# A change to a kernel

A Trainium2 kernel in Tile for eight cores. Each change is traced through the code before it is run; then its result is given, and at the end why.

## The inputs

From the reference program:

~~~python
D_MODEL = 1024
BATCH = 1
SEQ = 512
DEPTH = 1
GDN_HEADS = 8
GDN_HEAD_DIM = 128
GDN_WIDTH = GDN_HEADS * GDN_HEAD_DIM
GDN_CONV = 4
GDN_CHUNK = 64
SC_WIDTH = D_MODEL
SC_CONV = 3
N_EXPERTS = 32
TOP_K = 4
D_FF = D_MODEL
SWIGLU_LIMIT = 7.0
SWIGLU_ALPHA = 1.702
MOE_BLOCK = 128
NORM_EPS = 1e-6
IN_SPLITS = (3 * GDN_WIDTH, GDN_WIDTH, GDN_HEADS, GDN_HEADS, SC_WIDTH, SC_WIDTH, SC_WIDTH, D_MODEL, D_MODEL)
D_IN = 4 * GDN_WIDTH + 2 * GDN_HEADS + 3 * SC_WIDTH + 2 * D_MODEL
kernel_name = 'hybrid_gdn_shortconv_moe_block'
_drawn_inputs = setup_float32
def setup_float32(seed: int = 0) -> dict:
    key = jax.random.key(0)
    ks = jax.random.split(key, 20)
    f32 = jnp.float32
    L = DEPTH
    def nrm(k, shape, fan_in):
        return jax.random.normal(k, shape, f32) * (fan_in ** -0.5)
    def gain(k, shape):
        return 1.0 + 0.02 * jax.random.normal(k, shape, f32)
    def small(k, shape):
        return 0.01 * jax.random.normal(k, shape, f32)
    dt = jnp.exp(jax.random.uniform(ks[6], (L, GDN_HEADS), f32, math.log(1e-3), math.log(1e-1)))
    return {
        'x': jax.random.normal(ks[0], (BATCH, SEQ, D_MODEL), f32),
        'norm_mix_g': gain(ks[1], (L, D_MODEL)),
        'w_in': nrm(ks[2], (L, D_MODEL, D_IN), D_MODEL),
        'gdn_conv_w': nrm(ks[3], (L, GDN_CONV, 3 * GDN_WIDTH), GDN_CONV),
        'gdn_A_log': jnp.log(jax.random.uniform(ks[4], (L, GDN_HEADS), f32, 1.0, 16.0)),
        'gdn_dt_bias': dt + jnp.log(-jnp.expm1(-dt)),
        'gdn_norm_g': gain(ks[5], (L, GDN_HEAD_DIM)),
        'w_o_gdn': nrm(ks[7], (L, GDN_WIDTH, D_MODEL), GDN_WIDTH),
        'sconv_w': nrm(ks[8], (L, SC_CONV, SC_WIDTH), SC_CONV),
        'w_o_sconv': nrm(ks[9], (L, SC_WIDTH, D_MODEL), SC_WIDTH),
        'w_mix_out': nrm(ks[10], (L, D_MODEL, D_MODEL), D_MODEL),
        'norm_ffn_g': gain(ks[11], (L, D_MODEL)),
        'w_router': nrm(ks[12], (L, D_MODEL, N_EXPERTS), D_MODEL),
        'b_router': small(ks[13], (L, N_EXPERTS)),
        'w_gate_up': nrm(ks[14], (L, N_EXPERTS, D_MODEL, 2 * D_FF), D_MODEL),
        'b_gate_up': small(ks[15], (L, N_EXPERTS, 2 * D_FF)),
        'w_down': nrm(ks[16], (L, N_EXPERTS, D_FF, D_MODEL), D_FF),
        'b_down': small(ks[17], (L, N_EXPERTS, D_MODEL)),
        'norm_final_g': gain(ks[18], (D_MODEL,)),
    }
def setup_float32(seed=0):
    import zlib
    import numpy as np
    out = dict(_drawn_inputs(seed))
    spreads = {}
    factors = {'b_gate_up': 8.0, 'b_down': 8.0, 'norm_final_g': 2.911}
    for name, (base, spread) in spreads.items():
        noise = np.random.default_rng([zlib.crc32(name.encode()), seed]).standard_normal(out[name].shape)
        drawn = base * np.exp(spread * noise) if base else spread * noise
        out[name] = __import__('jax').numpy.asarray(drawn.astype(out[name].dtype))
    for name, factor in factors.items():
        out[name] = (out[name] * factor).astype(out[name].dtype)
    return out
def setup_inputs():
    return {k: jnp.asarray(v).astype(jnp.bfloat16) for k, v in setup_float32(0).items()}
~~~

## The kernel

This version passes the check below. Parts that the changes do not touch are left out, as marked.

~~~python
from contextlib import ExitStack
import concourse.bass as bass
import concourse.tile as tile
from concourse import mybir
AX = ("core_a", "core_b", "hbm")
F32 = mybir.dt.float32
F16 = mybir.dt.float16
BF = mybir.dt.bfloat16
I32 = mybir.dt.int32
ALU = mybir.AluOpType
ACTF = mybir.ActivationFunctionType
GROUPS = [list(range(8))]
CAP = 96
N1 = 20
N2 = 8
DEP = mybir.DependencyInfo(mybir.DependencyClass.Sync, mybir.DependencyReason.DATA)
NWARM = 18
NEG = -30000.0
EPS = 1e-6
def input_shard_spec():
    return {
        "gdn_A_log": (None, AX),
        "gdn_dt_bias": (None, AX),
        "sconv_w": (None, None, AX),
        "w_o_gdn": (None, None, AX),
        "w_o_sconv": (None, None, AX),
        "w_gate_up": (None, AX, None, None),
        "b_gate_up": (None, AX, None),
        "w_down": (None, AX, None, None),
    }
def kernel(tc, ins, outs):
    nc = tc.nc
    V, A, P, T, SP = nc.vector, nc.scalar, nc.gpsimd, nc.tensor, nc.sync
    ET = mybir.EngineType
# ... lines 35 to 38 left out
    with ExitStack() as st:
        cst = st.enter_context(tc.sbuf_pool(name="cst", bufs=1))
        per = st.enter_context(tc.sbuf_pool(name="per", bufs=1))
        tmp = st.enter_context(tc.sbuf_pool(name="tmp", bufs=2))
        wch2 = []
        wch1 = st.enter_context(tc.sbuf_pool(name="wch1", bufs=N1))
        g1 = ExitStack()
        wp = g1.enter_context(tc.sbuf_pool(name="wp", bufs=1))
        mx = g1.enter_context(tc.sbuf_pool(name="mx", bufs=1))
        ps = st.enter_context(tc.psum_pool(name="ps", bufs=8))
        def bank(shape, dtype=F32, name="pb"):
            return ps.tile(shape, dtype, tag="bank", name=name)
        sco = per.tile([128, 2, 8, 512], F16, name="sco")
        scall, oall = sco[:, 0], sco[:, 1]
        mrgT = per.tile([128, 8, 64], F16, name="mrgT")
        xpk = per.tile([64, 1024], F16, name="xpk")
        wpk = per.tile([64, 32], F16, name="wpk")
        xall = per.tile([128, 4, 1024], F16, name="xall")
        wall = per.tile([128, 4, 32], F16, name="wall")
        pall = sco[:, 0].bitcast(BF)
        fall = sco[:, 1].bitcast(BF)
        coll = st.enter_context(tc.collective(
            replica_groups=GROUPS, sems=9,
            shared_outs=[sco[:], mrgT[:], xall[:], wall[:]]))
        st.enter_context(tc.manual_schedule(engines={ET.PE, ET.Activation, ET.DVE, ET.SP}))
        def xchg(i, dst, src, **kw):
            inc = coll.remote_dma_broadcast_einops(dst, src, remote_sem=coll.sems[i], **kw)
            coll.wait_inc(coll.sems[i], inc, acquire=[dst])
        rows = cst.tile([32, 128], BF, name="rows")
        rows2 = cst.tile([64, 128], BF, name="rows2")
        warm = tmp.tile([128, 512], BF, name="warm", bufs=1)
# ... lines 70 to 72 left out
        for t in range(4):
            xt = mx.tile([128, 1024], BF, name=f"xin{t}", tag="xr", bufs=4)
            SP.dma_start(out=xt[:], in_=x_d[t * 128:(t + 1) * 128, :])
            xin.append(xt)
        dums = cst.tile([128, 1], F32, name="dums")
        V.memset(dums[:], 0.0)
        dumo = cst.tile([128, 1], F32, name="dumo")
        A.activation(dumo[:], dums[:], ACTF.Softplus)
        al = cst.tile([128, 2], BF, name="al")
        rowg = cst.tile([8, 128], BF, name="rowg")
        SP.dma_start(out=rowg[:], in_=ins["norm_mix_g"][0].rearrange("(k p) -> k p", p=128))
        offs = dict(q=0, k=1024, v=2048, z=3072, xs=4112, gb=5136, gc=6160, gA=7184, gB=8208)
        wb = {}
        def load_w(n):
            wb[n] = wp.tile([128, 8, 128], BF, name=f"w_{n}", tag="wblk", bufs=11)
            SP.dma_start(out=wb[n][:], in_=w_in[:, bass.ds(pid * 128 + offs[n], 128)].rearrange("(k p) c -> p k c", p=128))
        load_w("k")
        wab = wp.tile([128, 8, 2, 8], BF, name="wab")
# ... lines 91 to 101 left out
        xown = per.tile([64, 1024], BF, name="xown")
        SP.dma_start(out=xown[:], in_=x_d[bass.ds(pid * 64, 64), :])
        wr = per.tile([128, 8, 32], BF, name="wr")
        SP.dma_start(out=wr[:], in_=ins["w_router"][0].rearrange("(k p) c -> p k c", p=128))
        brt = per.tile([64, 32], BF, name="brt")
        SP.dma_start(out=brt[:], in_=ins["b_router"][0:1].to_broadcast([64, 32]))
        wog = wp.tile([128, 8, 128], BF, name="wog")
        wos = wp.tile([128, 8, 128], BF, name="wos")
        SP.dma_start(out=wos[:], in_=ins["w_o_sconv"][0].rearrange("(k p) c -> p k c", p=128))
        SP.dma_start(out=wog[:], in_=ins["w_o_gdn"][0].rearrange("(k p) c -> p k c", p=128))
        g3 = per.tile([128, 512], BF, name="g3")
        bdn = per.tile([64, 512], BF, name="bdn")
        chunks, cdma = {}, []
        order = [(0, j) for j in range(8)]
        for e in range(4):
            order += [(e + 1, j) for j in range(8) if e < 3] + [(e, 8 + j) for j in range(4)]
        def load_chunk(pool, i, on=None):
            e, j = order[i]
            if j < 8:
                c = pool.tile([128, 2048], BF, name=f"wgu{e}_{j}", tag="wch")
                d = SP.dma_start(out=c[:], in_=ins["w_gate_up"][0, e, j * 128:(j + 1) * 128, :])
            else:
                c = pool.tile([128, 2, 1024], BF, name=f"wdn{e}_{j}", tag="wch")
                d = SP.dma_start(out=c[:], in_=ins["w_down"][0, e].rearrange("(k p) c -> p k c", p=128)[:, 2 * (j - 8):2 * (j - 8) + 2, :])
            chunks[(e, j)] = c
            cdma.append(d)
            gate(d, cdma[-4] if len(cdma) > 3 else None)
            gate(d, on)
        nload = [0]
        def load(n, on=None):
            for _ in range(n):
                i = nload[0]
                nload[0] += 1
                load_chunk(wch1 if i < N1 or (i - N1) % (N1 + N2) >= N2 else wch2[0], i, on)
        def gate(d, on):
            if on is not None:
                tc.add_manual_dep(d.ins, on.ins.name, DEP)
        def diag(dtype, name, n=128, val=1.0):
            t = cst.tile([n, n], dtype, name=name)
            P.memset(t[:], 0.0)
            P.affine_select(out=t[:], in_=t[:], compare_op=ALU.not_equal, fill=val, base=0,
                            pattern=[[-1, n]], channel_multiplier=1)
            return t
        idf = diag(F32, "idf")
        triu = cst.tile([128, 128], F32, name="triu")
# ... lines 147 to 149 left out
        ioh = cst.tile([128, CAP], F16, name="ioh")
        P.iota(ioh[:], pattern=[[1, CAP]], base=1, channel_multiplier=0, allow_small_or_imprecise_dtypes=True)
        pwc = cst.tile([128, 4, 4], F32, name="pwc")
        for i, v in enumerate([-0.5, -1.0, 0.5, 2.718281828459045]):
            V.memset(pwc[:, i], v)
        onesf = cst.tile([128, 128], F32, name="onesf")
        V.memset(onesf[:], 1.0)
        onesh = cst.tile([128, 128], BF, name="onesh")
        V.memset(onesh[:], 1.0)
        idh = cst.tile([128, 128], F16, name="idh")
        V.tensor_copy(idh[:], idf[:])
        idb = cst.tile([128, 128], BF, name="idb")
        V.tensor_copy(idb[:], idf[:])
        tris = cst.tile([128, 128], BF, name="tris")
        V.tensor_sub(tris[:], triu[:], idf[:])
        id4 = mx.tile([128, 4, 128], F16, name="id4")
        mT4 = mx.tile([128, 4, 128], BF, name="mT4", tag="c5")
        blk4 = mx.tile([128, 4, 128], F16, name="blk4", tag="c7")
        off4 = mx.tile([128, 4, 128], F16, name="off4", tag="c8")
# ... lines 169 to 171 left out
        V.scalar_tensor_tensor(off4[:, 0], in0=tris[:], scalar=-1.0, in1=blk4[:, 0], op0=ALU.mult, op1=ALU.subtract)
        V.tensor_scalar(mT4[:, 0], triu[:], -1.0, -NEG, op0=ALU.add, op1=ALU.mult)
        for t_, s_ in ((id4, idh[:]), (mT4, mT4[:, 0]), (blk4, blk4[:, 0]), (off4, off4[:, 0])):
            for c in range(0 if t_ is id4 else 1, 4):
                P.tensor_copy(t_[:, c], s_)
        wu_p = bank([128, 512], name="wu_p")
        for i in range(NWARM):
            T.matmul(wu_p[:], lhsT=warm[:, 0:128], rhs=warm[:], start=True, stop=True)
        g_p = bank([128, 8], BF, name="g_p")
        T.transpose(g_p[:], rowg[:], idb[:8, :8])
        gcol = cst.tile([128, 8], F32, name="gcol")
        colv = cst.tile([128, 32], F32, name="colv")
        rT_p = []
        def load_colv_pe():
            rT_p.append(bank([128, 32], BF, name="rT_p"))
            T.transpose(rT_p[0][:], rows[:], idb[:32, :32])
        dgs = {}
        def build_dg(eng, n, taps, col0, step):
            t = mx.tile([128, 4, 128], F16, name=f"dg_{n}", tag=dict(k="c2", v="c3", q="c4", s="c13")[n])
            for j in range(taps):
                eng.tensor_scalar(t[:, j], idh[:], colv[:, col0 + step * j:col0 + step * j + 1], None, op0=ALU.mult)
            dgs[n] = t
        def powr(dst, src, which):
            n = src.shape[1]
            P.tensor_tensor(dst, src, pwc[:src.shape[0], which, 0:n], op=ALU.pow)
        ssx = cst.tile([128, 4], F32, name="ssx")
        ssx2 = cst.tile([128, 1], F32, name="ssx2")
        rx = cst.tile([128, 4], F32, name="rx")
        dgx = mx.tile([128, 4, 128], F16, name="dgx", tag="c1")
        junk = mx.tile([128, 1024], BF, name="junk", tag="jA")
        junk2 = mx.tile([128, 1024], BF, name="junk2", tag="jB")
        xT = mx.tile([128, 8, 512], F16, name="xT")
        pv = V.partition_id()
        wabs = cst.tile([128, 8, 2], BF, name="wabs")
        for j in range(2):
            t = 2 * j
            A.activation(junk[:], xin[t][:], ACTF.Square, accum_out=ssx[:, t:t + 1])
            w = 1024 if j == 0 else 512
            V.scalar_tensor_tensor(junk2[:, 0:w], in0=xin[t + 1][:, 0:w], scalar=1.0, in1=xin[t + 1][:, 0:w], op0=ALU.mult, op1=ALU.mult, accum_out=ssx[:, t + 1:t + 2])
            if j == 1:
                A.activation(junk[:, 0:512], xin[3][:, 512:1024], ACTF.Square, accum_out=ssx2[:])
                V.tensor_add(ssx[:, 3:4], ssx[:, 3:4], ssx2[:])
            V.tensor_scalar(ssx[:, t:t + 2], ssx[:, t:t + 2], 1.0 / 1024, EPS, op0=ALU.mult, op1=ALU.add)
            powr(rx[:, t:t + 2], ssx[:, t:t + 2], 0)
        V.tensor_copy(gcol[:], g_p[:])
# ... lines 217 to 219 left out
        def warmup(n):
            wu = bank([128, 512], name="wu_p")
            for _ in range(n):
                T.matmul(wu[:], lhsT=warm[:, 0:128], rhs=warm[:], start=True, stop=True)
        for j in range(2):
            for kb in range(4):
                pt = bank([128, 2, 256], name="xT_p")
                for ki in range(2):
                    k = 2 * kb + ki
                    for ti in range(2):
                        T.matmul(pt[:, ki, ti * 128:(ti + 1) * 128], lhsT=xin[2 * j + ti][:, k * 128:(k + 1) * 128], rhs=dgx[:, 2 * j + ti], start=True, stop=True)
                k = 2 * kb
                A.activation(xT[:, k, j * 256:(j + 1) * 256], pt[:, 0], ACTF.Copy, scale=gcol[:, k:k + 1])
                V.tensor_scalar(xT[:, k + 1, j * 256:(j + 1) * 256], pt[:, 1], gcol[:, k + 1:k + 2], None, op0=ALU.mult)
        alf = cst.tile([128, 2], F32, name="alf")
        V.tensor_copy(alf[:], al[:])
        neA = cst.tile([128, 1], F32, name="neA")
        P.tensor_tensor(neA[:], pwc[:, 3, 0:1], alf[:, 0:1], op=ALU.pow)
        V.tensor_scalar(neA[:], neA[:], -1.0, None, op0=ALU.mult)
        def proj(n):
            p = bank([128, 512], name=f"p_{n}")
            for k in range(8):
                T.matmul(p[:], lhsT=wb[n][:, k], rhs=xT[:, k], start=(k == 0), stop=(k == 7))
            return p
        def conv(n, taps, src):
            p = bank([128, 512], name=f"c_{n}")
            for j in range(taps):
                T.matmul(p[:], lhsT=dgs[n][:, j], rhs=src[:, j:j + 512], start=(j == 0), stop=(j == taps - 1))
            return p
        def t4(name, tag=None, bufs=None):
            return mx.tile([128, 4, 128], F16, name=name, tag=tag or name, bufs=bufs)
        def pads(n, w):
            pr = mx.tile([128, 516], F16, name=f"pr_{n}", tag=f"pr_{n}")
            P.memset(pr[:, 0:w], 0.0)
            return pr
# ... lines 255 to 260 left out
        spl = cst.tile([128, 4], F32, name="spl")
        A.activation(spl[:], ab_p[:, :, 0], ACTF.Softplus, bias=alf[:, 1:2])
        tb = cst.tile([128, 4], F32, name="tb")
        A.activation(tb[:], ab_p[:, :, 1], ACTF.Tanh, scale=0.5)
        load_colv_pe()
        pk = proj("k")
        gg = cst.tile([128, 4], F32, name="gg")
        V.tensor_scalar(gg[:], spl[:], neA[:], None, op0=ALU.mult)
        tgs = mx.tile([128, 4, 128], F32, name="tgs", tag="jB")
# ... lines 270 to 273 left out
        beta = cst.tile([128, 4], F32, name="beta")
        V.tensor_scalar(beta[:], tb[:], 0.5, 0.5, op0=ALU.mult, op1=ALU.add)
        A.activation(prk[:, 3:515], pk[:], ACTF.Copy)
        gc_p = bank([128, 4], name="gc_p")
        T.matmul(gc_p[:], lhsT=triu[:], rhs=gg[:], start=True, stop=True)
        gb_p = bank([128, 4, 128], name="gb_p")
        for c in range(4):
            T.matmul(gb_p[:, c], lhsT=onesf[:], rhs=tgs[:, c], start=True, stop=True)
        ngc = cst.tile([128, 4], F32, name="ngc")
        V.tensor_scalar(ngc[:], gc_p[:], -1.0, None, op0=ALU.mult)
        dT = mx.tile([128, 4, 128], F32, name="dT", tag="jA")
        V.tensor_add(dT[:], gb_p[:], mT4[:])
        ekd = cst.tile([128, 4], F32, name="ekd")
# ... lines 287 to 291 left out
        def silu2(n, cp):
            th = tmp.tile([128, 512], F16, name=f"th_{n}", tag="th", bufs=1)
            A.activation(th[:], cp[:], ACTF.Tanh, scale=0.5)
            s = mx.tile([128, 512], F16, name=f"s_{n}", tag=dict(k="c11", v="c12").get(n, f"s_{n}"))
            V.scalar_tensor_tensor(s[:], in0=th[:], scalar=1.0, in1=cp[:], op0=ALU.add, op1=ALU.mult)
            return s
        DT = t4("DT", "c6")
        egb = mx.tile([128, 4, 128], F16, name="egb")
# ... lines 300 to 303 left out
        P.tensor_tensor(DTa[:], DT[:], blk4[:], op=ALU.mult)
        A.activation(prv[:, 3:515], pvv[:], ACTF.Copy)
        sqk = tmp.tile([128, 512], BF, name="sqk", tag="sq", bufs=1)
        V.tensor_mul(sqk[:], kT[:], kT[:])
        ss_p = bank([128, 8], name="ss_p")
        def ssum(i, s):
            for c in range(4):
                T.matmul(ss_p[:, i * 4 + c:i * 4 + c + 1], lhsT=s[:, c * 128:(c + 1) * 128], rhs=onesh[:, 0:1], start=True, stop=True)
        kk_p = bank([128, 4, 128], name="kk_p")
        for c in range(4):
            cs = slice(c * 128, (c + 1) * 128)
            T.matmul(kk_p[:, c], lhsT=kT[:, cs], rhs=kT[:, cs], start=True, stop=True)
        ssum(0, sqk)
        cv = conv("v", 4, prv)
        ka = cst.tile([128, 4], F32, name="ka")
        V.tensor_scalar(ka[:], ss_p[:, 0:4], 4 * EPS, None, op0=ALU.add)
        rk2 = cst.tile([128, 4], F32, name="rk2")
        V.reciprocal(rk2[:], ka[:])
        vs = cst.tile([128, 4], F32, name="vs")
        powr(vs[:], ka[:], 2)
        V.tensor_mul(rk2[:], rk2[:], beta[:])
        AT = t4("AT0", "c16")
        for c in range(4):
            V.scalar_tensor_tensor(AT[:, c], in0=kk_p[:, c], scalar=rk2[:, c:c + 1], in1=DTa[:, c], op0=ALU.mult, op1=ALU.mult)
        TT = t4("TT0", "TT", 2)
# ... lines 329 to 332 left out
        PT = t4("PT", "c15")
        V.tensor_mul(PT[:], kk_p[:], DTb[:])
        NT = t4("NT", "c14")
        P.tensor_tensor(NT[:], PT[:], off4[:], op=ALU.mult)
        wmix = []
        def load_wmix(k0, k1):
            for k in range(k0, k1):
                w_ = wp.tile([128, 1024], BF, name=f"wmix{k}", tag="wblk", bufs=11)
                d = SP.dma_start(out=w_[:], in_=ins["w_mix_out"][0][k * 128:(k + 1) * 128, :])
                cdma.append(d)
                gate(d, cdma[-4])
                wmix.append(w_)
# ... lines 345 to 348 left out
        def fill(n=1):
            for _ in range(n):
                if fills:
                    fills.pop(0)()
        fv = {}
        def fproj(n, fin):
            def step(i):
                def f():
                    if i == 0:
                        fv["p_" + n] = bank([128, 512], name=f"p_{n}")
                    for k in (2 * i, 2 * i + 1):
                        T.matmul(fv["p_" + n][:], lhsT=wb[n][:, k], rhs=xT[:, k], start=(k == 0), stop=(k == 7))
                    if i == 3:
                        fin(fv["p_" + n])
                return f
            for i in range(4):
                fills.append(step(i))
        def evac_to(n, func=None, scale=1.0):
            def fin(p):
                t = mx.tile([128, 512], F16, name=f"e_{n}", tag=dict(xs="zs", gb="c10").get(n, f"e_{n}"))
                fv[n + "_i"] = A.activation(t[:], p[:], func or ACTF.Copy, scale=scale)
                fv[n] = t
            return fin
        fproj("xs", evac_to("xs"))
        def fin_gc(p):
            V.tensor_mul(prs[:, 2:514], p[:], fv["xs"][:])
        fproj("gc", fin_gc)
        ghalf = cst.tile([128, 1], F32, name="ghalf")
        V.tensor_scalar(ghalf[:], colv[:, 23:24], 0.5, None, op0=ALU.mult)
        def f_xo():
            xo_p = bank([128, 8, 64], BF, name="xo_p")
            for k in range(8):
                T.transpose(xo_p[:, k], xown[:, k * 128:(k + 1) * 128], idb[:64, :64])
            A.activation(xoT[:], xo_p[:], ACTF.Copy)
        xoT = mx.tile([128, 8, 64], F32, name="xoT", tag="jB")
        fproj("gb", evac_to("gb"))
        build_dg(V, "s", 3, 20, 1)
        def f_conv():
            scp = conv("s", 3, prs)
            sc = mx.tile([128, 512], F16, name="sc", tag="sc")
            d = V.tensor_mul(sc[:], scp[:], fv["gb"][:])
            load(1, d)
            xchg(0, scall, sc[:], repeat="R p f -> S p R f")
        fills.append(f_conv)
        def fin_z(p):
            t = mx.tile([128, 512], F16, name="e_z", tag="c9")
            A.activation(t[:], p[:], ACTF.Tanh, scale=0.5)
            zs = mx.tile([128, 512], F16, name="zs", tag="zs")
            V.scalar_tensor_tensor(zs[:], in0=t[:], scalar=1.0, in1=p[:], op0=ALU.add, op1=ALU.mult)
            fv["zs"] = zs
# ... lines 399 to 402 left out
        def tr4(src, name):
            p = bank([128, 4, 128], F16, name=name)
            for c in range(4):
                T.transpose(p[:, c], src[:, c], idh[:])
            return p
        def mm4(lhs, rhs, name):
            p = bank([128, 4, 128], name=name)
            for c in range(4):
                T.matmul(p[:, c], lhsT=lhs[:, c], rhs=rhs[:, c], start=True, stop=True)
            return p
        def addmm(lhs, rhs, add, name):
            p = bank([128, 4, 128], name=name + "p")
            t = t4(name, name[:2], 2 if name[:2] == "TT" else None)
            for c in range(4):
                T.matmul(p[:, c], lhsT=lhs[:, c], rhs=rhs[:, c], start=True, stop=(c < 2))
                if c >= 2:
                    T.matmul(p[:, c], lhsT=idh[:], rhs=add[:, c], start=False, stop=True)
            V.tensor_add(t[:, 0:2], p[:, 0:2], add[:, 0:2])
            A.activation(t[:, 2:4], p[:, 2:4], ACTF.Copy)
            return t
# ... lines 423 to 431 left out
        egc = cst.tile([128, 4], F32, name="egc")
        egl = cst.tile([128, 4], F32, name="egl")
        for lv in range(4):
# ... lines 435 to 441 left out
            if prev is not None:
                TT = addmm(prev, TT, TT, f"TT{lv}")
            prev = a2
            a_, at_ = a2, at2
            if lv == 0:
                A.activation(prq[:, 3:515], pq[:], ACTF.Copy)
                A.activation(egb[:], gb_p[:], ACTF.Exp)
                Nf_p = tr4(NT, "Nf_p")
                fill(2)
            elif lv == 1:
                Nf = t4("Nf", "c5")
                V.tensor_copy(Nf[:], Nf_p[:])
                A.activation(egl[:], gb_p[:, :, 127], ACTF.Exp)
                A.activation(egc[:], ngc[:], ACTF.Exp, scale=-1.0)
                A.activation(ekd[:], ekd[:], ACTF.Exp)
                vt_p = tr4(vT[:].rearrange("p (c i) -> p c i", c=4), "vt_p")
                cq = conv("q", 4, prq)
                qT = silu2("q", cq)
            elif lv == 2:
                R0 = mx.tile([128, 4, 2, 128], F16, name="R0", tag="xr", bufs=4)
                aqT = mx.tile([128, 4, 2, 128], F16, name="aqT", tag="xr", bufs=4)
                V.tensor_scalar(vs[:], vs[:], 0.5, None, op0=ALU.mult)
                V.tensor_mul(ekd[:], ekd[:], rk2[:])
                for c in range(2):
                    A.activation(R0[:, c, 0], vt_p[:, c], ACTF.Copy, scale=vs[:, c:c + 1])
                    A.activation(R0[:, c, 1], kt_p[:, c], ACTF.Copy, scale=egc[:, c:c + 1])
                kq_p = bank([128, 4, 128], name="kq_p")
                for c in range(4):
                    cs = slice(c * 128, (c + 1) * 128)
                    T.matmul(kq_p[:, c], lhsT=kT[:, cs], rhs=qT[:, cs], start=True, stop=True)
                fill(2)
        sqq = tmp.tile([128, 512], BF, name="sqq", tag="sq", bufs=1)
        P.tensor_tensor(sqq[:], qT[:], qT[:], op=ALU.mult)
        for c in range(2, 4):
            A.activation(R0[:, c, 0], vt_p[:, c], ACTF.Copy, scale=vs[:, c:c + 1])
            A.activation(R0[:, c, 1], kt_p[:, c], ACTF.Copy, scale=egc[:, c:c + 1])
        V.tensor_mul(aqT[:, :, 1], kq_p[:], DTb[:])
        fill(2)
        TT = addmm(prev, TT, TT, "TT4")
        ssum(1, sqq)
        rqe = cst.tile([128, 4], F32, name="rqe")
        V.tensor_scalar(rqe[:], ss_p[:, 4:8], 4 * EPS, 128 * EPS, op0=ALU.add, op1=ALU.mult)
        fill(1)
        for c in range(4):
            A.activation(aqT[:, c, 0], kt_p[:, c], ACTF.Copy, scale=ekd[:, c:c + 1])
        Mp = mm4(TT, Nf, "Mp")
        MTp = mm4(Nf, TT, "MTp")
        M, MT = t4("M", "c15"), t4("MT", "c2")
        V.tensor_copy(M[:], Mp[:])
        A.activation(MT[:], MTp[:], ACTF.Copy)
        fill(2)
        def apply(lhs, R, name):
            Rn = mx.tile([128, 4, 2, 128], F16, name=name, tag="xr", bufs=4)
            for hh in range(2):
                p = bank([128, 2, 2, 128], name=f"{name}p{hh}")
                for c in range(2):
                    T.matmul(p[:, c], lhsT=lhs[:, 2 * hh + c], rhs=R[:, 2 * hh + c], start=True, stop=True)
                if hh == 0:
                    V.tensor_copy(Rn[:, 0:2], p[:])
                else:
                    A.activation(Rn[:, 2:4], p[:], ACTF.Copy)
            return Rn
        M2p = mm4(MT, M, "M2p")
        M2 = t4("M2", "c1")
        V.tensor_copy(M2[:, 0:2], M2p[:, 0:2])
        A.activation(M2[:, 2:4], M2p[:, 2:4], ACTF.Copy)
        IMT = t4("IMT", "c3")
        V.tensor_add(IMT[:], MT[:], id4[:])
        R1 = apply(TT, R0, "R1")
        fill(1)
        GT = addmm(M2, IMT, IMT, "GT")
        fill(2)
        UW = apply(GT, R1, "UW")
# ... lines 515 to 518 left out
        S = [None]
        def s_evac(c, sp):
            s = mx.tile([128, 128], F16, name=f"S{c + 1}")
            A.activation(s[:], sp[:], ACTF.Copy)
            S.append(s)
        load_wmix(5, 8)
        load(1)
        for j in range(2):
            f_ = slice(512 * j, 512 * j + 512)
            SP.dma_start(out=g3[64 * j:64 * j + 64], in_=ins["norm_final_g"].rearrange("(o d) -> o d", o=1)[:, f_].to_broadcast([64, 512]))
            SP.dma_start(out=bdn[32 * j:32 * j + 32], in_=ins["b_down"][0][:, f_])
        s0 = bank([128, 128], name="S_p0")
        T.matmul(s0[:], lhsT=aqT[:, 0, 0], rhs=UW[:, 0, 0], start=True, stop=True)
        s_evac(0, s0)
        trp = bank([128, 2, 2, 128], name="trp")
        for c in (1, 2):
            T.matmul(trp[:, c - 1], lhsT=UW[:, c, 1], rhs=aqT[:, c], start=True, stop=True)
        trq = bank([128, 128], name="trq")
        T.matmul(trq[:], lhsT=UW[:, 3, 1], rhs=aqT[:, 3, 1], start=True, stop=True)
        for c in (1, 2):
            V.scalar_tensor_tensor(AcT[:, c], in0=idh[:], scalar=egl[:, c:c + 1], in1=trp[:, c - 1, 0], op0=ALU.mult, op1=ALU.subtract)
# ... lines 540 to 543 left out
        sso = cst.tile([128, 4], F32, name="sso")
        ro = cst.tile([128, 4], F32, name="ro")
        dgo = t4("dgo", "c8")
        oT = mx.tile([128, 512], F16, name="oT", tag="c14")
        def o_mm(c):
            d = o_p[c // 2][:, c % 2]
            T.matmul(d, lhsT=aqT[:, c, 1], rhs=UW[:, c, 0], start=True, stop=(c == 0))
            if c > 0:
                T.matmul(d, lhsT=QeT[:, c], rhs=S[c][:], start=False, stop=True)
        def o_stat(c):
            jo = tmp.tile([128, 128], F32, name="jo", tag="jo")
            d = o_p[c // 2][:, c % 2]
            A.activation(jo[:], d, ACTF.Square, accum_out=sso[:, c:c + 1])
            V.tensor_copy(oraw[:, c], d)
        def o_pow(j):
            s_ = slice(2 * j, 2 * j + 2)
            V.scalar_tensor_tensor(sso[:, s_], in0=sso[:, s_], scalar=1.0 / 128, in1=rqe[:, s_], op0=ALU.mult, op1=ALU.add)
            powr(ro[:, s_], sso[:, s_], 0)
        def o_dg(j):
            for c in (2 * j, 2 * j + 1):
                V.tensor_scalar(dgo[:, c], idh[:], ro[:, c:c + 1], None, op0=ALU.mult)
        def o_out(j):
            oT_p = bank([128, 2, 128], name="oT_p")
            for c in range(2):
                T.matmul(oT_p[:, c], lhsT=oraw[:, 2 * j + c], rhs=dgo[:, 2 * j + c], start=True, stop=True)
            f_ = slice(256 * j, 256 * j + 256)
            d = V.scalar_tensor_tensor(oT[:, f_], in0=oT_p[:].rearrange("p c i -> p (c i)"), scalar=ghalf[:], in1=fv["zs"][:, f_], op0=ALU.mult, op1=ALU.mult)
            xchg(1 + j, oall[:, :, f_], oT[:, f_], repeat="R p f -> S p R f")
            if j == 1:
                load(3, d)
        def s_step(c):
            sp = bank([128, 128], name=f"S_p{c}")
            T.matmul(sp[:], lhsT=aqT[:, c, 0], rhs=UW[:, c, 0], start=True, stop=False)
            T.matmul(sp[:], lhsT=AcT[:, c], rhs=S[c][:], start=False, stop=True)
            s_evac(c, sp)
        o_mm(0)
        fill(1)
# ... lines 581 to 599 left out
        wrf = mx.tile([128, 8, 32], F32, name="wrf", tag="c9")
        V.tensor_copy(wrf[:], wr[:])
        def pos8(m):
            return 2 * (m % 4) + m // 4
        g2c = mx.tile([128, 8, 64], F16, name="g2c", tag="c13")
        for k in range(8):
            V.tensor_scalar(g2c[:, pos8(k)], onesh[:, 0:64], colv[:, 24 + k:25 + k], None, op0=ALU.mult)
        fill(99)
        rT2_p = bank([128, 64], BF, name="rT2_p")
        T.transpose(rT2_p[:], rows2[:], idb[:64, :64])
        bcol = cst.tile([128, 64], F32, name="bcol")
        V.tensor_copy(bcol[:], rT2_p[:])
# ... lines 612 to 614 left out
        mB = mx.tile([128, 512], F32, name="mB", tag="xr", bufs=4)
        V.scalar_tensor_tensor(mB[:], in0=fv["gB"][:], scalar=1.0, in1=yb_p[:], op0=ALU.add, op1=ALU.mult)
        mA = mx.tile([128, 512], F32, name="mA", tag="xr", bufs=4)
        mrg = mx.tile([128, 512], F16, name="mrg", tag="c10")
        for j in range(2):
            f_ = slice(256 * j, 256 * j + 256)
            ya_p = bank([128, 256], name="ya_p")
            for k in range(8):
                T.matmul(ya_p[:], lhsT=wog[:, k], rhs=oall[:, k, f_], start=(k == 0), stop=(k == 7))
            V.scalar_tensor_tensor(mA[:, f_], in0=fv["gA"][:, f_], scalar=1.0, in1=ya_p[:], op0=ALU.add, op1=ALU.mult)
            d = V.tensor_add(mrg[:, f_], mA[:, f_], mB[:, f_])
        xchg(3, mrgT[:], mrg[:].rearrange("p (s f) -> p s f", s=8), rearrange="R p S f -> S p R f")
        load(4, d)
# ... lines 628 to 631 left out
        hT = per.tile([128, 4, 2, 64], F32, name="hT")
        for a in range(2):
            V.scalar_tensor_tensor(hT[:, :, a], in0=hp[:, 4 * a:4 * a + 4], scalar=0.5, in1=xoT[:, 4 * a:4 * a + 4], op0=ALU.mult, op1=ALU.add)
        sqh = mx.tile([128, 8, 64], F16, name="sqh", tag="c11")
        A.activation(sqh[:], hT[:].rearrange("p k a t -> p (k a) t"), ACTF.Square)
        hg = mx.tile([128, 8, 64], F32, name="hg", tag="jA")
        hgh = mx.tile([128, 8, 64], F16, name="hgh", tag="c12")
        V.tensor_mul(hgh[:], hT[:].rearrange("p k a t -> p (k a) t"), g2c[:])
        ssh_p = bank([64, 1], name="ssh_p")
        for k in range(8):
            T.matmul(ssh_p[:], lhsT=sqh[:, k], rhs=onesh[:, 0:1], start=(k == 0), stop=(k == 7))
        xps = []
        for n in range(2):
            xp = bank([64, 4, 128], F16, name=f"xp{n}")
            for k in range(4):
                T.transpose(xp[:, k], hgh[:, pos8(4 * n + k)], idh[:])
            xps.append(xp)
        ssh = cst.tile([64, 1], F32, name="ssh")
        V.tensor_scalar(ssh[:], ssh_p[:], 1.0 / 1024, EPS, op0=ALU.mult, op1=ALU.add)
        r2 = cst.tile([64, 1], F32, name="r2")
        powr(r2[:], ssh[:], 0)
        V.tensor_mul(hg[:], hT[:].rearrange("p k a t -> p (k a) t"), g2c[:])
        for n in range(2):
            dst = xpk[:, n * 512:(n + 1) * 512].rearrange("p (k d) -> p k d", k=4)
            if n == 0:
                V.tensor_scalar(dst, xps[n][:], r2[:], None, op0=ALU.mult)
            else:
                A.activation(dst, xps[n][:], ACTF.Copy, scale=r2[:])
        xchg(4, xall[:], xpk[:], repeat="R (q p) f -> S (R p) q f", sizes=dict(q=4, p=16))
        lg_p = bank([64, 32], name="lg_p")
        for k in range(8):
            T.matmul(lg_p[:], lhsT=hg[:, pos8(k)], rhs=wrf[:, k], start=(k == 0), stop=(k == 7))
        lg = cst.tile([64, 32], F32, name="lg")
        V.scalar_tensor_tensor(lg[:], in0=lg_p[:], scalar=r2[:], in1=brt[:], op0=ALU.mult, op1=ALU.add)
        m8 = cst.tile([64, 8], F32, name="m8")
        V.max(m8[:], lg[:])
        nm = cst.tile([64, 1], F32, name="nm")
        V.tensor_scalar(nm[:], m8[:, 0:1], -1.0, None, op0=ALU.mult)
        ex = cst.tile([64, 32], F32, name="ex")
        A.activation(ex[:], lg[:], ACTF.Exp, bias=nm[:])
        m4 = cst.tile([64, 8], F32, name="m4")
        V.memset(m4[:], 3.0e38)
        V.tensor_copy(m4[:, 0:4], m8[:, 0:4])
        mr = cst.tile([64, 32], F32, name="mr")
        V.match_replace(mr[:], m4[:], lg[:], -3.0e38)
        msk = cst.tile([64, 32], F32, name="msk")
        V.tensor_tensor(msk[:], mr[:], lg[:], op=ALU.not_equal)
        em = cst.tile([64, 32], F32, name="em")
        sm = cst.tile([64, 1], F32, name="sm")
        V.scalar_tensor_tensor(em[:], in0=msk[:], scalar=1.0, in1=ex[:], op0=ALU.mult, op1=ALU.mult, accum_out=sm[:])
        rs = cst.tile([64, 1], F32, name="rs")
        V.reciprocal(rs[:], sm[:])
        d = V.tensor_scalar(wpk[:], em[:], rs[:], None, op0=ALU.mult)
        wpk2 = cst.tile([64, 64], F16, name="wpk2")
        wT = cst.tile([64, 2, 64], F16, name="wT")
        V.memset(wT[:], 0.0)
        xchg(5, wall[:], wpk[:], repeat="R (q p) f -> S (R p) q f", sizes=dict(q=4, p=16))
        for j in range(2):
            V.tensor_copy(wpk2[:, 32 * j:32 * j + 32], wpk[:])
# ... lines 691 to 693 left out
        T.transpose(wT_p[:], wpk2[:], idh[:64, :64])
        A.activation(wT[0:32, 0], wT_p[0:32], ACTF.Copy)
        A.activation(wT[32:64, 1], wT_p[32:64], ACTF.Copy)
        g1.close()
        mx = st.enter_context(tc.sbuf_pool(name="mx2", bufs=1, reuse_waits="tile"))
        wch2.append(st.enter_context(tc.sbuf_pool(name="wch2", bufs=N2, reuse_waits="tile")))
        part = mx.tile([128, 4, 1024], BF, name="part")
        fin = mx.tile([128, 512], BF, name="fin")
        jh = mx.tile([128, 512], BF, name="jh")
        h = mx.tile([128, 512], F32, name="h")
        pair = mx.tile([128, 128], F32, name="pair")
        wl = cst.tile([128, 4, 4], F32, name="wl")
        V.tensor_copy(wl[:], wall[:, :, bass.ds(pv * 4, 4)])
        load(48 - nload[0])
        mk = cst.tile([128, 16], BF, name="mk")
        V.tensor_scalar(mk[:], wl[:].rearrange("p q e -> p (q e)"), 0.0, None, op0=ALU.is_gt)
        rk_p = bank([128, 16], name="rk_p")
        T.matmul(rk_p[:], lhsT=tris[:], rhs=mk[:], start=True, stop=False)
        for d in range(1, 4):
            T.matmul(rk_p[:, 4 * d:16], lhsT=onesh[:], rhs=mk[:, 0:16 - 4 * d], start=False, stop=(d == 3))
        pos = cst.tile([128, 16], F32, name="pos")
        V.scalar_tensor_tensor(pos[:], in0=rk_p[:], scalar=1.0, in1=mk[:], op0=ALU.add, op1=ALU.mult)
        sel = mx.tile([128, 4, 4, CAP], F16, name="sel")
        for q in range(4):
            V.tensor_tensor(sel[:, q], ioh[:].unsqueeze(1).to_broadcast([128, 4, CAP]), pos[:, q * 4:q * 4 + 4].unsqueeze(2).to_broadcast([128, 4, CAP]), op=ALU.is_equal)
        xg = mx.tile([128, 8, 4, CAP], F16, name="xg")
        for kg in range(2):
            xp_ = [bank([128, 4, CAP], name="xg_p") for _ in range(4)]
            for q in range(4):
                for k in range(4):
                    T.matmul(xp_[k][:], lhsT=xall[:, q, (4 * kg + k) * 128:(4 * kg + k + 1) * 128], rhs=sel[:, q], start=(q == 0), stop=(q == 3))
            for k in range(4):
                if k % 2 == 0:
                    A.activation(xg[:, 4 * kg + k], xp_[k][:], ACTF.Copy)
                else:
                    V.tensor_copy(xg[:, 4 * kg + k], xp_[k][:])
        swT = mx.tile([CAP, 4, 4, 128], BF, name="swT")
        sws = {}
        def build_sw(e):
            for q in range(4):
                sw = tmp.tile([128, CAP], BF, name="sw", tag="sw", bufs=4)
                V.tensor_scalar(sw[:], ioh[:], pos[:, q * 4 + e:q * 4 + e + 1], wl[:, q, e:e + 1], op0=ALU.is_equal, op1=ALU.mult)
                sws[e, q] = sw
        def build_swT(e):
            sp = bank([CAP, 4, 128], BF, name="swT_p")
            for q in range(4):
                T.transpose(sp[:, q], sws[e, q][:], idb[:])
            A.activation(swT[:, e], sp[:], ACTF.Copy)
        yv = mx.tile([CAP, 4, 1024], BF, name="yv")
        hid = {}
        def gate_up(e, hf):
            if hf == 0:
                hid[e] = mx.tile([128, 8, CAP], F16, name="hid", tag="hid", bufs=2)
            gp = bank([128, 4, CAP], name="gp")
            up = bank([128, 4, CAP], name="up")
            for (dst, base) in ((gp, 0), (up, 1024)):
                for m in range(4):
                    c0 = base + (hf * 4 + m) * 128
                    for k in range(8):
                        T.matmul(dst[:, m], lhsT=chunks[(e, k)][:, c0:c0 + 128], rhs=xg[:, k, e], start=(k == 0), stop=(k == 7))
            ga = mx.tile([128, 4, CAP], F16, name="ga", tag="ga", bufs=2)
            ua = mx.tile([128, 4, CAP], F16, name="ua", tag="ua", bufs=2)
            for m in range(4):
                b0 = e * 16 + hf * 4 + m
                V.tensor_scalar(ga[:, m], gp[:, m], bcol[:, b0:b0 + 1], 7.0, op0=ALU.add, op1=ALU.min)
            ht = mx.tile([128, 4, CAP], F16, name="ht", tag="ht", bufs=2)
            A.activation(ht[:], ga[:], ACTF.Tanh, scale=0.851)
            for m in range(4):
                b0 = e * 16 + hf * 4 + m
                V.tensor_scalar(ua[:, m], up[:, m], bcol[:, b0 + 8:b0 + 9], 7.0, op0=ALU.add, op1=ALU.min)
            V.tensor_scalar(ua[:], ua[:], -7.0, 1.0, op0=ALU.max, op1=ALU.add)
            V.tensor_mul(ga[:], ga[:], ua[:])
            V.scalar_tensor_tensor(hid[e][:, hf * 4:hf * 4 + 4], in0=ht[:], scalar=1.0, in1=ga[:], op0=ALU.add, op1=ALU.mult)
        def down(e):
            for n in range(2):
                yp = bank([CAP, 512], name="yp")
                for k in range(8):
                    T.matmul(yp[:], lhsT=hid[e][:, k], rhs=chunks[(e, 8 + k // 2)][:, k % 2, n * 512:(n + 1) * 512], start=(k == 0), stop=(k == 7))
                A.activation(yv[:, e, n * 512:(n + 1) * 512], yp[:], ACTF.Copy, scale=0.5)
        def residual():
            hp2 = bank([128, 512], name="hp2")
            for k in range(4):
                T.matmul(hp2[:, k * 128:(k + 1) * 128], lhsT=hT[:, k].rearrange("p a t -> p (a t)"), rhs=idf[:], start=True, stop=True)
            A.activation(h[:], hp2[:], ACTF.Copy)
            bp = bank([128, 512], name="bp")
            T.matmul(bp[:], lhsT=wT[:].rearrange("p a t -> p (a t)"), rhs=bdn[:], start=True, stop=True)
            V.tensor_add(h[:], h[:], bp[:])
        def combine(n, es, add):
            f_ = slice(512 * n, 512 * n + 512)
            for q in range(4):
                cp = bank([128, 512], name="cp")
                pe_add = add and q % 2 == 1
                for e in es:
                    T.matmul(cp[:], lhsT=swT[:, e, q], rhs=yv[:, e, f_], start=(e == es[0]), stop=(e == es[-1] and not pe_add))
                if pe_add:
                    T.matmul(cp[:], lhsT=idb[:], rhs=part[:, q, f_], start=False, stop=True)
                if q % 2 == 1:
                    A.activation(part[:, q, f_], cp[:], ACTF.Copy)
                elif add:
                    V.tensor_add(part[:, q, f_], cp[:], part[:, q, f_])
                else:
                    V.tensor_copy(part[:, q, f_], cp[:])
        V.memset(pair[:], 0.0)
        for a in range(2):
            for b in range(2):
                V.tensor_copy(pair[64 * a:64 * a + 64, 64 * b:64 * b + 64], idf[64 * a:64 * a + 64, 64 * a:64 * a + 64])
        gate_up(0, 0)
        build_sw(0)
        gate_up(0, 1)
        build_swT(0)
        gate_up(1, 0)
        down(0)
        residual()
        build_sw(1)
        gate_up(1, 1)
        build_swT(1)
        gate_up(2, 0)
        down(1)
        build_sw(2)
        gate_up(2, 1)
        build_swT(2)
        gate_up(3, 0)
        down(2)
        build_sw(3)
        gate_up(3, 1)
        build_swT(3)
        for n in range(2):
            combine(n, [0, 1, 2], False)
        down(3)
        for n in range(2):
            combine(n, [3], True)
            xchg(6 + n, pall[64 * n:64 * n + 64], part[:, :, 512 * n:512 * n + 512], rearrange="R (S p) q f -> S (q p) R f", sizes=dict(p=16))
        fp = bank([128, 512], name="fp")
        T.matmul(fp[:], lhsT=idf[:], rhs=h[:], start=True, stop=False)
        warmup(4)
        for r in range(8):
            T.matmul(fp[:], lhsT=idb[:], rhs=pall[:, r], start=False, stop=(r == 7))
        ssf = cst.tile([128, 1], F32, name="ssf")
        A.activation(jh[:], fp[:], ACTF.Square, accum_out=ssf[:])
        ssf_p = bank([128, 1], name="ssf_p")
        T.matmul(ssf_p[:], lhsT=pair[:], rhs=ssf[:], start=True, stop=True)
        V.tensor_scalar(ssf[:], ssf_p[:], 1.0 / 1024, EPS, op0=ALU.mult, op1=ALU.add)
        r3 = cst.tile([128, 1], F32, name="r3")
        powr(r3[:], ssf[:], 0)
# ... lines 838 to 840 left out
        for a in range(2):
            (SP if a == 0 else A).dma_start(out=ov[a], in_=fall[64 * a:64 * a + 64])
~~~

## The check

Each version is built for the chip and then run in the instruction-level simulator with its race detector on. The run must end, and the outputs must be finite and agree with the reference within bounds. A version can fail by a data race, a semaphore race, a deadlock, NaN or inf, wrong values, a read of memory that it has not written, or a refusal by the build. The simulator fills memory that was never written with NaN and refuses most reads of bytes that still belong to an earlier tile. Tile gives a tile its slot at its first write; tiles of one tag take their slots in the order in which the code first writes them, while other ready work may be reordered; a deadlock over slots is found when the kernel is built. The race detector takes semaphore waits and drains, with what follows from them, as order. Queue order serves between TensorE's matmuls and transposes, except in the row-tile case below; on another engine it does not order a compute instruction's write after an earlier compute instruction's read, whatever the distance. It also counts as data races, when nothing orders them, two engines on one PSUM bank and 32-partition quadrant, reads included; two matmuls from different row tiles of one tiling mode into one bank and quadrant; and two Pool instructions in which different Q7 cores both read or both write the same 16 partitions, the cores being counted from each operand's start partition. A wait on an engine's compute instruction covers its earlier compute instructions. Most reads of SBUF or PSUM bytes last written under another tensor's name are refused, padding included.

## Change 1, to the kernel above

~~~diff
--- before.py
+++ after.py
@@ -711,6 +711,9 @@
         T.matmul(rk_p[:], lhsT=tris[:], rhs=mk[:], start=True, stop=False)
         for d in range(1, 4):
             T.matmul(rk_p[:, 4 * d:16], lhsT=onesh[:], rhs=mk[:, 0:16 - 4 * d], start=False, stop=(d == 3))
+        ct_p = bank([128, 4], name="ct_p")
+        for q in range(4):
+            T.matmul(ct_p[:], lhsT=onesh[:], rhs=mk[:, 4 * q:4 * q + 4], start=(q == 0), stop=(q == 3))
         pos = cst.tile([128, 16], F32, name="pos")
         V.scalar_tensor_tensor(pos[:], in0=rk_p[:], scalar=1.0, in1=mk[:], op0=ALU.add, op1=ALU.mult)
         sel = mx.tile([128, 4, 4, CAP], F16, name="sel")
@@ -727,6 +730,10 @@
                     A.activation(xg[:, 4 * kg + k], xp_[k][:], ACTF.Copy)
                 else:
                     V.tensor_copy(xg[:, 4 * kg + k], xp_[k][:])
+        cnt = mx.tile([128, 4], I32, name="cnt")
+        V.tensor_copy(cnt[:], ct_p[:])
+        cmax = mx.tile([128, 1], I32, name="cmax")
+        V.tensor_reduce(cmax[:], ct_p[:], axis=mybir.AxisListType.X, op=ALU.max)
         swT = mx.tile([CAP, 4, 4, 128], BF, name="swT")
         sws = {}
         def build_sw(e):
@@ -741,7 +748,8 @@
             A.activation(swT[:, e], sp[:], ACTF.Copy)
         yv = mx.tile([CAP, 4, 1024], BF, name="yv")
         hid = {}
-        def gate_up(e, hf):
+        def gate_up(e, hf, xs_=None):
+            xs_ = xg[:, :, e] if xs_ is None else xs_
             if hf == 0:
                 hid[e] = mx.tile([128, 8, CAP], F16, name="hid", tag="hid", bufs=2)
             gp = bank([128, 4, CAP], name="gp")
@@ -750,7 +758,7 @@
                 for m in range(4):
                     c0 = base + (hf * 4 + m) * 128
                     for k in range(8):
-                        T.matmul(dst[:, m], lhsT=chunks[(e, k)][:, c0:c0 + 128], rhs=xg[:, k, e], start=(k == 0), stop=(k == 7))
+                        T.matmul(dst[:, m], lhsT=chunks[(e, k)][:, c0:c0 + 128], rhs=xs_[:, k], start=(k == 0), stop=(k == 7))
             ga = mx.tile([128, 4, CAP], F16, name="ga", tag="ga", bufs=2)
             ua = mx.tile([128, 4, CAP], F16, name="ua", tag="ua", bufs=2)
             for m in range(4):
@@ -764,12 +772,13 @@
             V.tensor_scalar(ua[:], ua[:], -7.0, 1.0, op0=ALU.max, op1=ALU.add)
             V.tensor_mul(ga[:], ga[:], ua[:])
             V.scalar_tensor_tensor(hid[e][:, hf * 4:hf * 4 + 4], in0=ht[:], scalar=1.0, in1=ga[:], op0=ALU.add, op1=ALU.mult)
-        def down(e):
+        def down(e, dst=None):
+            dst = yv[:, e] if dst is None else dst
             for n in range(2):
                 yp = bank([CAP, 512], name="yp")
                 for k in range(8):
                     T.matmul(yp[:], lhsT=hid[e][:, k], rhs=chunks[(e, 8 + k // 2)][:, k % 2, n * 512:(n + 1) * 512], start=(k == 0), stop=(k == 7))
-                A.activation(yv[:, e, n * 512:(n + 1) * 512], yp[:], ACTF.Copy, scale=0.5)
+                A.activation(dst[:, n * 512:(n + 1) * 512], yp[:], ACTF.Copy, scale=0.5)
         def residual():
             hp2 = bank([128, 512], name="hp2")
             for k in range(4):
@@ -793,6 +802,34 @@
                     V.tensor_add(part[:, q, f_], cp[:], part[:, q, f_])
                 else:
                     V.tensor_copy(part[:, q, f_], cp[:])
+        def extra(e, p):
+            posp = mx.tile([128, 4], F32, name="posp")
+            V.tensor_scalar(posp[:], pos[:].rearrange("p (q e) -> p e q", e=4)[:, e], -float(p * CAP), None, op0=ALU.add)
+            sel2 = mx.tile([128, 4, CAP], F16, name="sel2")
+            sp = bank([CAP, 4, 128], BF, name="swT_p")
+            for q in range(4):
+                V.tensor_scalar(sel2[:, q], ioh[:], posp[:, q:q + 1], None, op0=ALU.is_equal)
+                sw = tmp.tile([128, CAP], BF, name="sw", tag="sw", bufs=4)
+                V.tensor_scalar(sw[:], sel2[:, q], wl[:, q, e:e + 1], None, op0=ALU.mult)
+                T.transpose(sp[:, q], sw[:], idb[:])
+            swT2 = mx.tile([CAP, 4, 128], BF, name="swT2")
+            A.activation(swT2[:], sp[:], ACTF.Copy)
+            xg2 = mx.tile([128, 8, CAP], F16, name="xg2")
+            for k in range(8):
+                xp = bank([128, CAP], name="xg_p")
+                for q in range(4):
+                    T.matmul(xp[:], lhsT=xall[:, q, k * 128:(k + 1) * 128], rhs=sel2[:, q], start=(q == 0), stop=(q == 3))
+                V.tensor_copy(xg2[:, k], xp[:])
+            for hf in range(2):
+                gate_up(e, hf, xg2)
+            yv2 = mx.tile([CAP, 1024], BF, name="yv2")
+            down(e, yv2)
+            for n in range(2):
+                f_ = slice(512 * n, 512 * n + 512)
+                for q in range(4):
+                    cp = bank([128, 512], name="cp")
+                    T.matmul(cp[:], lhsT=swT2[:, q], rhs=yv2[:, f_], start=True, stop=True)
+                    V.tensor_add(part[:, q, f_], cp[:], part[:, q, f_])
         V.memset(pair[:], 0.0)
         for a in range(2):
             for b in range(2):
@@ -819,6 +856,15 @@
         build_swT(3)
         for n in range(2):
             combine(n, [0, 1, 2], False)
+        with tc.If(nc.values_load(cmax[0:1, 0:1], min_val=0, max_val=512) > CAP):
+            for e in range(4):
+                ce = nc.values_load(cnt[0:1, e:e + 1], min_val=0, max_val=512)
+                with tc.If(ce > CAP):
+                    for j in range(12):
+                        load_chunk(wch1, order.index((e, j)))
+                    for p in range(1, -(-512 // CAP)):
+                        with tc.If(ce > p * CAP):
+                            extra(e, p)
         down(3)
         for n in range(2):
             combine(n, [3], True)
~~~

### Trace

1. The hunks, in order.
- Router hunk: `ct_p` takes a bank (tag "bank", 8 slots) and four matmuls sum `mk[:, 4 * q:4 * q + 4]` over partitions and q.
- After the gather: `cnt` [128,4] I32 and `cmax` [128,1] I32 in `mx`, both read from `ct_p` by VectorE.
- `gate_up` gets `xs_`, by default `xg[:, :, e]`; its matmul reads `xs_[:, k]`.
- `down` gets `dst`, by default `yv[:, e]`.
- `extra(e, p)`: `posp`, `sel2`, `swT2`, `xg2`, `yv2` in `mx`; tag "sw" in `tmp`; several banks; calls to `gate_up` and `down`; adds into `part`.
- Before `down(3)`: `tc.If` on `cmax`, inside it per-expert and per-pass Ifs, `load_chunk(wch1, ...)` and `extra`.

2. `ct_p`. The lhsT is `onesh[:]`, 128x128 BF, and the rhs is 4 columns of `mk`, so the output is [128,4] F32 in one bank. `mk` comes from `wl` flattened as "(q e)", so columns 4q..4q+3 are the four experts of block q. start is at q=0 and stop at q=3: the token count per expert on every partition. Its flags cannot touch `rk_p`, since two live tiles have separate banks. This closes.

3. Can the longer life of `ct_p` starve the banks? During the gather, kg=0 takes 4 banks and kg=1 takes 4 more. With `ct_p`, at least one of the second four must wait for an evacuation of the first four. Those evacuations are issued on ScalarE and VectorE before kg=1's, and need only kg=0's matmuls, so no cycle forms. `cnt` and `cmax` follow the gather's evacuations on VectorE and release the bank.

4. Operand check. VectorE reads F32 from PSUM and writes I32 to SBUF, with one PSUM input each. The PSUM page of the Trainium skill allows VectorE reads of PSUM; the 4-byte rule concerns writes into PSUM. The reduction is a max along the free axis, not an accumulating add. Counts up to 512 are exact in fp32. Both tiles are written before `values_load`. This closes.

5. `xs_` default. `xg[:, :, e]` has shape [128,8,CAP], and `xs_[:, k]` equals the former `xg[:, k, e]`. Likewise `yv[:, e]` followed by `dst[:, n * 512:(n + 1) * 512]` is the former slice. The calls outside the If are unchanged in address.

6. Space. Visible sums in bytes per partition: `wch1` 20*4096 = 81920; `wch2` 32768; `per` about 34800; `cst` about 6240; `tmp` about 4900. `mx2` held part 8192, fin 1024, jh 1024, h 2048, pair 512, sel 3072, xg 6144, swT 4096, yv 8192, hid 3072, ga, ua and ht 1536 each: 41984. Added: sel2 768, swT2 1024, xg2 1536, yv2 2048 and three small tiles of about 32 each, 5472. The total is about 208000, against about 212,800 usable. It fits on the printed lines.

7. `extra` arithmetic. For p=1, `posp = pos - 96`, so positions 97..192 match `ioh` values 1..96, and unrouted tokens give -96 and no match. The pass count is ceil(512/96) = 6, so p runs 1..5. For p=5, positions 481..576 cover the rest. `sel2` is F16 like `xall`, `sw` and `idb` are BF, and `sp` is BF. The product `swT2` x `yv2` is [128,512]. The writes precede the reads inside the block. This closes.

8. Slots inside the If. A loaded expert takes 12 of 20 `wch1` slots; earlier chunks there (dn1, gu3, dn2) have only readers written earlier, so they can be released. "hid" has 2 slots, and each extra pass writes one and reads it in `down(e, yv2)`. No slot cycle is visible.

9. Which Python names do the conditional calls rebind? `load_chunk` ends with `chunks[(e, j)] = c`, and j runs to 11, so for e=3 it replaces `chunks[(3, 8)]` to `chunks[(3, 11)]`. `gate_up` with hf=0 runs `hid[e] = mx.tile(...)`, so `extra(3, 1)` to `extra(3, 5)` each replace `hid[3]`. The Python bodies always execute while the kernel is traced, whichever way the chip's branch goes.

10. Who reads these names afterwards? For experts 0, 1 and 2, `down(0)`, `down(1)` and `down(2)` were all traced before the If, with the original tiles. `down(3)` is traced after it: `lhsT=hid[e][:, k], rhs=chunks[(e, 8 + k // 2)]`. It therefore names the `hid` tile from `extra(3, 5)` and the four `wdn3_*` tiles loaded under `ce > CAP`. Their only writers lie inside the conditional blocks.

11. Is the block taken? There are 512*4/32 = 64 tokens per expert on average, and the version before, with no overflow path, passes with CAP = 96. So an expert above 96 is unlikely. Even an overflow of expert 3 would have to exceed 5*96 = 480 tokens for the last `hid` to be written. On any realistic count `hid[3]`, as `down(3)` sees it, is unwritten.

12. Could the reused slots hold the right data by chance? With slots taken in rotation, the "hid" tiles number 0..3 for the main pass and 4..23 for the 20 extra passes; number 23 falls in slot 1, as did the original `hid[3]`. So that one might coincide physically, although it is a different tile. For `wch1`, main allocations are 0..39: i=28..47 occupy 20..39, with dn3 at 36..39, slots 16..19. The conditional loads are 40..87, and dn3's new tiles are 84..87, slots 4..7. Those slots last received allocations 24..27, which are `wgu3_0` to `wgu3_3`. With the loads skipped, `down(3)` would read gate-up weights as down weights. This does not close.

13. Correction to step 8's reach: the original dn3 tiles and the original `hid[3]` lose their only later reader, so their slots are free before `down(3)`; that adds no cycle but removes any protection of the right data.

14. Remaining: the gates on `cdma[-4]` cross block borders. How the builder carries these through nested Ifs, the Trainium skill does not say, and no printed line shows a refusal. `part` is written by `combine(n, [0, 1, 2], False)` before the If and added to afterwards, which is consistent.

15. Weighing. The certain fault is `down(3)` reading tiles whose only writes sit in skipped branches. Its bytes were last written under other tiles' names, or not under that name at all, and the check refuses such a read before any value is compared. A build refusal of the nested Ifs, or a deadlock, is only possible. Wrong values would follow only if the read were let through. The forecast is a read of memory that still holds another tile's data.

Verdict before the run: it reads memory that it has not written, or goes out of bounds (chance of passing: 4 in 100).

### Result

The version read memory that it had not written, or went out of bounds.

~~~text
concourse.bass_interp.WorkerFailure: Worker process crashed during simulation: 1 (exit code 1), 2 (exit code 1), 3 (exit code 1), 4 (exit code 1), 5 (exit code 1), 6 (exit code 1), 7 (exit code 1), 8 (exit code 1)
Worker 1 raised RuntimeError: Attempt to read data for sbuf tensor hid_7703 (id: 647) accessed memory that's potentially conflicting with
- hid_1903 (line 754, id: 276)
(The other workers' errors are in this exception's `raised`, and on stderr.)
~~~

## Trying a fix

Steps 9 and 10 found it. The refused read is of hid_7703, the tile that line 754 last bound to hid[3] under extra(3, 5); its slot still belongs to hid_1903. The four wdn3 chunks carry the same slip. Issuing down(3) before the If cures both names at once.

~~~diff
--- before.py
+++ after.py
@@ -857,4 +857,5 @@
         for n in range(2):
             combine(n, [0, 1, 2], False)
+        down(3)
         with tc.If(nc.values_load(cmax[0:1, 0:1], min_val=0, max_val=512) > CAP):
             for e in range(4):
@@ -866,5 +867,4 @@
                         with tc.If(ce > p * CAP):
                             extra(e, p)
-        down(3)
         for n in range(2):
             combine(n, [3], True)
~~~

down(3) now names the hid tile and wdn3 chunks of the main pass, all written unconditionally, and extra rebinds names nobody reads later. All 20 wch1 slots and both hid slots can be free before the block. No tile is added, so the total of step 6 stands. A fault hidden so far, in the chained gates across arms or in the join, remains the main risk. Chance of passing: 77 in 100.

The patched version passed the check.

The pass confirms that `down(3)`, issued before the block, reads tiles written outside it. It does not show that an arm was taken, so the overflow arithmetic stays unproven, and the patched version was not run on a chip. The patch cures the fault, adds no tile and gives up no part of the change. It mends the `wdn3_*` chunks too, though no run tested them alone. Both hunks are one move.

## Why change 1 failed

The rule comes from the code. The Python body of a `tc.If` always runs while the kernel is built, so the dictionary entries it rebinds stay rebound after the join, whichever way the branch goes. Before the change no conditional block stood between the writing of these tiles and `down(3)`.

A chip would be harmed too (not run): with the arms skipped, `down(3)` would take weights from slots that the skipped loads never filled.

The trace in hindsight. Steps 9 and 10 decided it, and step 10 holds. Recounted: 20 extra `hid` tiles, the last number 23; order entries 44 to 47 as `wch1` allocations 36 to 39; conditional loads 40 to 87, the last four, if slots rotate, in slots 4 to 7; 5472 added bytes. Step 9 slips in one detail that changes nothing: `load_chunk` does not end with `chunks[(e, j)] = c`, since the `cdma` append and two gates follow it.

Step 12 rests on a guess that slots rotate, and step 11 infers the untaken branch, since no count is printed. The first result settles step 14's doubt about nested Ifs at build, and shows that the tiles of step 6 fit, since the simulation ran. The pass of the patched version agrees: with the read ahead of the block, neither the gates across the arms nor the join failed the check.

To carry over. When a conditional block reuses helpers that rebind Python dictionaries of tiles, list every read traced after the join and check that its tile is written whichever way the branch goes. Issue such a read before the block where the data allow it. If the old names are restored instead, check that the arms' tiles do not need the slots that the tiles of those names still hold.
